# A change to a kernel

A Trainium2 kernel in Tile for eight cores. Each change is traced through the code before it is run; then its result is given, and at the end why.

## The inputs

From the reference program:

~~~python
D_MODEL = 1024
BATCH = 1
SEQ = 512
DEPTH = 2
N_EVEN = (DEPTH + 1) // 2
N_ODD = DEPTH // 2
D_A = D_MODEL // 2
D_B = D_MODEL // 2
CONV_A = 31
CONV_B = 3
D_IN_EVEN = 2 * D_A + 3 * D_B
D_RNN = D_MODEL
RNN_BLOCK = 256
RNN_HEADS = D_RNN // RNN_BLOCK
CONV_C = 4
LRU_C = 8.0
N_EXPERTS = 16
N_EXPERT_GROUPS = 4
EXPERTS_PER_GROUP = N_EXPERTS // N_EXPERT_GROUPS
TOP_K = 2
D_EXPERT = D_MODEL
MOE_BLOCK = 128
LN_EPS = 1e-5
ALPHA = (2.0 * DEPTH) ** 0.25
BETA = (8.0 * DEPTH) ** -0.25
kernel_name = "hybrid_conformer_shortconv_rglru_grouped_moe_deepnorm"
_drawn_inputs = setup_float32
def setup_float32(seed: int = 0) -> dict:
    key = jax.random.key(0)
    ks = jax.random.split(key, 26)
    nrm = lambda k, shape, s: jax.random.normal(k, shape, jnp.float32) * s
    a0 = jax.random.uniform(ks[19], (N_ODD, D_RNN), jnp.float32, 0.9, 0.999)
    s0 = a0 ** (1.0 / LRU_C)
    lam = jnp.log(s0) - jnp.log1p(-s0)
    return {
        "x": nrm(ks[0], (BATCH, SEQ, D_MODEL), 1.0),
        "ln1_g": 1.0 + nrm(ks[1], (DEPTH, D_MODEL), 0.02),
        "ln1_b": nrm(ks[2], (DEPTH, D_MODEL), 0.02),
        "ln2_g": 1.0 + nrm(ks[3], (DEPTH, D_MODEL), 0.02),
        "ln2_b": nrm(ks[4], (DEPTH, D_MODEL), 0.02),
        "even_w_in": nrm(ks[5], (N_EVEN, D_MODEL, D_IN_EVEN), D_MODEL ** -0.5),
        "even_a_dw": nrm(ks[6], (N_EVEN, CONV_A, D_A), CONV_A ** -0.5),
        "even_a_dw_b": nrm(ks[7], (N_EVEN, D_A), 0.02),
        "even_a_ln_g": 1.0 + nrm(ks[8], (N_EVEN, D_A), 0.02),
        "even_a_ln_b": nrm(ks[9], (N_EVEN, D_A), 0.02),
        "even_b_dw": nrm(ks[10], (N_EVEN, CONV_B, D_B), CONV_B ** -0.5),
        "even_w_out": nrm(ks[11], (N_EVEN, D_A + D_B, D_MODEL), BETA * (D_A + D_B) ** -0.5),
        "odd_w_in": nrm(ks[12], (N_ODD, D_MODEL, 2 * D_RNN), D_MODEL ** -0.5),
        "odd_c_dw": nrm(ks[13], (N_ODD, CONV_C, D_RNN), CONV_C ** -0.5),
        "odd_c_dw_b": nrm(ks[14], (N_ODD, D_RNN), 0.02),
        "odd_w_gate_a": nrm(ks[15], (N_ODD, RNN_HEADS, RNN_BLOCK, RNN_BLOCK), RNN_BLOCK ** -0.5),
        "odd_b_gate_a": nrm(ks[16], (N_ODD, RNN_HEADS, RNN_BLOCK), 0.02),
        "odd_w_gate_x": nrm(ks[17], (N_ODD, RNN_HEADS, RNN_BLOCK, RNN_BLOCK), RNN_BLOCK ** -0.5),
        "odd_b_gate_x": nrm(ks[18], (N_ODD, RNN_HEADS, RNN_BLOCK), 0.02),
        "odd_lam": lam,
        "odd_w_out": nrm(ks[20], (N_ODD, D_RNN, D_MODEL), BETA * D_RNN ** -0.5),
        "w_router": nrm(ks[21], (D_MODEL, N_EXPERTS), D_MODEL ** -0.5),
        "b_router": nrm(ks[22], (N_EXPERTS,), 0.01),
        "moe_w1": nrm(ks[23], (DEPTH, N_EXPERTS, D_MODEL, D_EXPERT), D_MODEL ** -0.5),
        "moe_w3": nrm(ks[24], (DEPTH, N_EXPERTS, D_MODEL, D_EXPERT), D_MODEL ** -0.5),
        "moe_w2": nrm(ks[25], (DEPTH, N_EXPERTS, D_EXPERT, D_MODEL), BETA * D_EXPERT ** -0.5),
    }
def setup_float32(seed=0):
    import zlib
    import numpy as np
    out = dict(_drawn_inputs(seed))
    spreads = {}
    factors = {'even_a_ln_g': 3.03, 'even_a_ln_b': 4.335, 'odd_b_gate_a': 32.962, 'odd_b_gate_x': 8.0}
    for name, (base, spread) in spreads.items():
        noise = np.random.default_rng([zlib.crc32(name.encode()), seed]).standard_normal(out[name].shape)
        drawn = base * np.exp(spread * noise) if base else spread * noise
        out[name] = __import__('jax').numpy.asarray(drawn.astype(out[name].dtype))
    for name, factor in factors.items():
        out[name] = (out[name] * factor).astype(out[name].dtype)
    return out
def setup_inputs():
    return {k: jnp.asarray(v).astype(jnp.bfloat16) for k, v in setup_float32(0).items()}
~~~

## The kernel

This version passes the check below.

~~~python
import numpy as np
import ml_dtypes
import concourse.bass as bass
from concourse import mybir
BF = mybir.dt.bfloat16
F32 = mybir.dt.float32
AF = mybir.ActivationFunctionType
ALU = mybir.AluOpType
AX = mybir.AxisListType
GROUP = [list(range(8))]
ALPHA = float((2.0 * 2) ** 0.25)
EPS = 1e-5
P = 128
CAP = 128
IN_W = 289
W0 = 67
OWN = 64
def input_shard_spec():
    c = ("core_a", "core_b", "hbm")
    g = ("core_a", "core_b")
    return {
        "even_a_dw": (None, None, g),
        "even_a_dw_b": (None, g),
        "even_b_dw": (None, None, g),
        "moe_w1": (None, c, None, None),
        "moe_w3": (None, c, None, None),
        "moe_w2": (None, c, None, None),
    }
def _tables():
    eye = np.eye(P, dtype=np.float32)
    tri = (np.arange(P)[:, None] < np.arange(P)[None, :]).astype(np.float32)
    iota = np.broadcast_to(np.arange(P, dtype=np.float32)[None, :], (P, P))
    one = np.ones((P, P), np.float32)
    consts = np.concatenate([eye, 0.5 * eye, one, one / 1024.0, one / 512.0, tri, iota], axis=1)
    core = np.zeros((8, P, 16), np.float32)
    for c in range(8):
        core[c, :, 9] = c % 2
        if c > 0:
            core[c, :, c - 1] = 1.0
            core[c, :, 8] = 1.0
    bf = ml_dtypes.bfloat16
    return consts.astype(bf), core.reshape(8 * P, 16)
def kernel(tc, ins, outs):
    from contextlib import ExitStack
    nc = tc.nc
    with ExitStack() as ctx:
        ctx.enter_context(tc.manual_schedule())
        _body(ctx, tc, nc, ins, outs[0])
def _body(ctx, tc, nc, ins, out):
    pool = ctx.enter_context(tc.sbuf_pool(name="one", bufs=1))
    wpool = ctx.enter_context(tc.sbuf_pool(name="w", bufs=11))
    fpool = ctx.enter_context(tc.sbuf_pool(name="f", bufs=12))
    bpool = ctx.enter_context(tc.sbuf_pool(name="b", bufs=7))
    spool = ctx.enter_context(tc.sbuf_pool(name="s", bufs=2))
    pspool = ctx.enter_context(tc.psum_pool(name="ps", bufs=8))
    def ps(shape=(P, 512), dt=F32):
        return pspool.tile(list(shape), dt, tag="ps", name="ps")
    def ft(shape=(P, 8, W0), dt=F32):
        return fpool.tile(list(shape), dt, tag="f", name="ft")
    def bt(shape=(P, 8, W0)):
        return bpool.tile(list(shape), BF, tag="b", name="bt")
    def small(shape, dt=F32, tag=None):
        return spool.tile(list(shape), dt, tag=tag or "s%d" % int(np.prod(shape[1:])), name="sm")
    def bc(ap, shape, axis=1):
        return ap.unsqueeze(axis).to_broadcast(list(shape))
    consts_np, core_np = _tables()
    consts_d = nc.inline_tensor(consts_np, name="consts_tab")
    core_d = nc.inline_tensor(core_np, name="core_tab")
    x = ins["x"]
    xw_all = wpool.tile([P, 4, 1024], BF, tag="w", name="xw")
    xw, xw2 = xw_all[:, 0:3], xw_all[:, 3]
    winA = wpool.tile([P, 4, 8, P], BF, tag="w", name="winA")
    diagA = wpool.tile([P, 31, P], BF, tag="w", name="diagA")
    xT_all = wpool.tile([P, 8, IN_W + P], BF, tag="w", name="xT")
    xT, winB = xT_all[:, :, 0:IN_W], xT_all[:, :, IN_W:IN_W + P]
    coret = pool.tile([P, 16], F32, name="coret")
    consts = pool.tile([P, 7 * P], BF, name="consts")
    prm = pool.tile([P, P], BF, name="prm")
    adw = pool.tile([P, P], BF, name="adw")
    nc.sync.dma_start(out=adw[0:31, :], in_=ins["even_a_dw"][0])
    nc.scalar.dma_start(out=consts[:], in_=consts_d[:, :])
    ident, half, ones, ones1k, ones512, tri, iota = (consts[:, i * P:(i + 1) * P] for i in range(7))
    nc.sync.dma_start(out=adw[31:34, :], in_=ins["even_b_dw"][0])
    nc.sync.dma_start(out=adw[34:35, :], in_=ins["even_a_dw_b"][:, :])
    sp_pid = nc.sync.partition_id()
    sp_g, sp_h = sp_pid // 2, sp_pid % 2
    act_pid = nc.scalar.partition_id()
    dve_pid = nc.vector.partition_id()
    dve_h, own_h = dve_pid % 2, dve_pid // 4
    nc.sync.dma_start(out=xw[:, 1, :], in_=x[0, bass.ds(sp_h * 256, P), :])
    nc.sync.dma_start(out=xw[:, 2, :], in_=x[0, bass.ds(sp_h * 256 + P, P), :])
    nc.sync.dma_start(out=xw[64:128, 0, :], in_=x[0, bass.ds(((sp_h + 1) % 2) * 256 + 192, 64), :])
    nc.scalar.dma_start(out=coret[:], in_=core_d[bass.ds(act_pid * P, P), :])
    win0 = ins["even_w_in"][0].rearrange("(k p) n -> p k n", p=P)
    wsec = {}
    for i, (nm, c0) in enumerate((("ag", 512), ("av", 0), ("bc", 1536), ("bx", 2048), ("bb", 1024))):
        wsec[nm] = winA[:, i] if i < 4 else winB
        nc.sync.dma_start(out=wsec[nm], in_=win0[:, :, bass.ds(sp_g * P + c0, P)])
    nc.scalar.dma_start(out=xw2[64:128, :], in_=x[0, bass.ds(act_pid * 64, 64), :])
    nc.scalar.dma_start(out=xw2[0:64, :], in_=x[0, bass.ds(((act_pid + 7) % 8) * 64, 64), :])
    row = 0
    prow = {}
    for nm in ("even_a_ln_g", "even_a_ln_b", "ln1_g", "ln1_b", "ln2_g", "ln2_b", "odd_lam"):
        n = int(np.prod(ins[nm].shape)) // P
        prow[nm] = row
        nc.gpsimd.dma_start(out=prm[row:row + n, :], in_=ins[nm][:, :].rearrange("l (k p) -> (l k) p", p=P))
        row += n
    prow["odd_c_dw"] = row
    nc.gpsimd.dma_start(out=prm[row:row + 32, :], in_=ins["odd_c_dw"][0].rearrange("t (k p) -> (t k) p", p=P))
    row += 32
    wr = pool.tile([P, 8, 16], BF, name="wr")
    nc.gpsimd.dma_start(out=wr[:], in_=ins["w_router"][:, :].rearrange("(k p) n -> p k n", p=P))
    brow = pool.tile([1, 3 * 1024 + 16], BF, name="brow")
    nc.gpsimd.dma_start(out=brow[0:1, 3072:3088], in_=ins["b_router"][:].rearrange("(o n) -> o n", o=1))
    nc.gpsimd.dma_start(out=brow[0:1, 0:1024], in_=ins["odd_c_dw_b"][:, :])
    nc.gpsimd.dma_start(out=brow[0:1, 1024:2048], in_=ins["odd_b_gate_a"][:, :, :].rearrange("o h j -> o (h j)"))
    nc.gpsimd.dma_start(out=brow[0:1, 2048:3072], in_=ins["odd_b_gate_x"][:, :, :].rearrange("o h j -> o (h j)"))
    epst = pool.tile([P, 2], F32, name="epst")
    nc.vector.memset(epst[:, 0:1], EPS)
    nc.vector.memset(epst[:, 1:2], 1e-30)
    dmy = pool.tile([P, 2], F32, name="dmy")
    nc.vector.memset(dmy[:], 1.0)
    def table(fn):
        nc.scalar.activation(dmy[:, 0:1], dmy[:, 1:2], fn)
    table(AF.Tanh)
    NSLOT = 11
    pending = []
    state = {"free": NSLOT, "tiles": {}}
    def plan(key, src, c0):
        pending.append((key, src, c0))
    def pump(n, after=None):
        for _ in range(min(n, len(pending))):
            key, src, c0 = pending.pop(0)
            state["free"] -= 1
            assert state["free"] >= 0
            if src is None:
                t = wpool.tile([P, 16, 256], BF, tag="w", name="wg")
                if after is not None:
                    nc.vector.tensor_copy(t[0:1, 0, 0:1], after)
                    nc.vector.tensor_copy(t[0:1, 8, 0:1], after)
                nc.sync.dma_start(out=t[:, 0:8, :], in_=ins["odd_w_gate_a"][0].rearrange("h (k p) j -> p (h k) j", p=P))
                nc.sync.dma_start(out=t[:, 8:16, :], in_=ins["odd_w_gate_x"][0].rearrange("h (k p) j -> p (h k) j", p=P))
            else:
                t = wpool.tile([P, 8, 512], BF, tag="w", name="wt")
                if after is not None:
                    nc.vector.tensor_copy(t[0:1, 0, 0:1], after)
                nc.sync.dma_start(out=t[:], in_=src.rearrange("(k p) n -> p k n", p=P)[:, :, c0:c0 + 512])
            state["tiles"][key] = t
    def wget(key):
        return state["tiles"][key]
    def wfree(n):
        state["free"] += n
    def plan_moe(l):
        for e in range(2):
            w1, w3, w2 = (ins[n][l, e] for n in ("moe_w1", "moe_w3", "moe_w2"))
            for h in range(2):
                plan((l, e, "w1", h), w1, h * 512)
                plan((l, e, "w3", h), w3, h * 512)
            for h in range(2):
                plan((l, e, "w2", h), w2, h * 512)
    state["free"] -= 4
    for h in range(2):
        plan(("wo0", h), ins["even_w_out"][0], h * 512)
    plan_moe(0)
    win1 = ins["odd_w_in"][0]
    for h in range(2):
        plan(("wx", h), win1, 1024 + h * 512)
    plan("wg", None, 0)
    for h in range(2):
        plan(("wy", h), win1, h * 512)
    for h in range(2):
        plan(("wo1", h), ins["odd_w_out"][0], h * 512)
    plan_moe(1)
    pump(4)
    prmT = pool.tile([P, P], F32, name="prmT")
    adwT = pool.tile([P, 35], F32, name="adwT")
    pt = ps((P, 35))
    nc.tensor.matmul(pt[:], lhsT=adw[0:35, :], rhs=ident[0:35, 0:35], start=True, stop=True)
    nc.vector.tensor_copy(adwT[:], pt[:])
    diagB = pool.tile([P, 3, P], BF, name="diagB")
    for k in range(3):
        nc.vector.tensor_scalar(diagB[:, k, :], ident, scalar1=adwT[:, 31 + k:32 + k], scalar2=None, op0=ALU.mult)
    identm = pool.tile([P, P], BF, name="identm")
    for k in range(31):
        col = adwT[:, k:k + 1]
        if k % 3 == 2:
            nc.scalar.activation(diagA[:, k, :], half, AF.Copy, scale=col)
        else:
            nc.vector.tensor_scalar(diagA[:, k, :], half, scalar1=col, scalar2=None, op0=ALU.mult)
    nc.vector.tensor_scalar(identm[:], ident, scalar1=coret[:, 9:10], scalar2=None, op0=ALU.mult)
    def pcol(nm, i):
        return prmT[:, prow[nm] + i:prow[nm] + i + 1]
    def load_prmT():
        pt2 = ps((P, row))
        nc.tensor.matmul(pt2[:], lhsT=prm[0:row, :], rhs=ident[0:row, 0:row], start=True, stop=True)
        nc.vector.tensor_copy(prmT[:, 0:row], pt2[:])
    diagC = pool.tile([P, 32, P], BF, name="diagC")
    def build_diagC():
        for i in range(32):
            nc.gpsimd.tensor_scalar(diagC[:, i, :], ident, scalar1=pcol("odd_c_dw", i), scalar2=None, op0=ALU.mult)
    spl = pool.tile([P, 8], F32, name="spl")
    def softplus():
        lamc = prmT[:, prow["odd_lam"]:prow["odd_lam"] + 8]
        s0, s1 = small((P, 8), tag="sp0"), small((P, 8), tag="sp1")
        nc.vector.tensor_scalar(s0[:], lamc, scalar1=-1.0, scalar2=None, op0=ALU.mult)
        nc.vector.tensor_tensor(s1[:], s0[:], lamc, op=ALU.max)
        nc.vector.tensor_scalar(s0[:], s0[:], scalar1=0.0, scalar2=None, op0=ALU.max)
        nc.scalar.activation(s1[:], s1[:], AF.Exp, scale=-1.0)
        nc.scalar.activation(s1[:], s1[:], AF.Ln, bias=1.0)
        nc.vector.tensor_tensor(spl[:], s0[:], s1[:], op=ALU.add)
        nc.vector.tensor_scalar(spl[:], spl[:], scalar1=-4.0, scalar2=None, op0=ALU.mult)
    def stats_tail(pm, n):
        mean = small((P, n), tag="st0")
        msq = small((P, n), tag="st1")
        nc.scalar.activation(msq[:], pm[:, 0, :], AF.Square)
        nc.vector.tensor_copy(mean[:], pm[:, 0, :])
        var = small((P, n), tag="st2")
        nc.vector.scalar_tensor_tensor(var[:], in0=pm[:, 1, :], scalar=EPS, in1=msq[:], op0=ALU.add, op1=ALU.subtract)
        std = small((P, n), tag="st3")
        nc.scalar.activation(std[:], var[:], AF.Sqrt)
        return mean, std
    def normalize(z, y, pm, nk, n):
        mean, std = stats_tail(pm, n)
        nc.vector.tensor_tensor(z[:], y[:], bc(mean[:], (P, nk, n)), op=ALU.subtract)
        rstd = small((P, n), tag="st4")
        nc.vector.reciprocal(rstd[:], std[:])
        return rstd
    def layer_norm(xb, halves, off, n, poff, g, b, l, then):
        y, ysq, ybf = ft((P, 8, n)), bt((P, 8, n)), bt((P, 8, n))
        pm = ps((P, 2, n))
        sls = [slice(h * 4, h * 4 + 4) for h in range(2)]
        for h, sl in enumerate(sls):
            nc.vector.scalar_tensor_tensor(y[:, sl, :], in0=xb[:, sl, off:off + n], scalar=ALPHA,
                                           in1=halves[h][:, :, poff:poff + n], op0=ALU.mult, op1=ALU.add)
            nc.scalar.activation(ysq[:, sl, :], y[:, sl, :], AF.Square)
            nc.vector.tensor_copy(ybf[:, sl, :], y[:, sl, :])
        for r, src in enumerate((ybf, ysq)):
            for k in range(8):
                nc.tensor.matmul(pm[:, r, :], lhsT=ones1k, rhs=src[:, k, :], start=(k == 0), stop=(k == 7))
        z, o = ft((P, 8, n)), ft((P, 8, n))
        rstd = normalize(z, y, pm, 8, n)
        then()
        for h, sl in enumerate(sls):
            nc.vector.tensor_tensor(z[:, sl, :], z[:, sl, :], bc(rstd[:], (P, 4, n)), op=ALU.mult)
            for k in range(h * 4, h * 4 + 4):
                gg, bb = pcol(g, l * 8 + k), pcol(b, l * 8 + k)
                if k in (0, 1, 4):
                    nc.scalar.activation(o[:, k, :], z[:, k, :], AF.Identity, scale=gg, bias=bb)
                else:
                    nc.vector.tensor_scalar(o[:, k, :], z[:, k, :], scalar1=gg, scalar2=bb, op0=ALU.mult, op1=ALU.add)
        return o
    every = pool.tile([P, 4, 1024], BF, name="every")
    everyg = pool.tile([P, 4, 16], BF, name="everyg")
    AGPAT = "R (p a) f -> S (R p) a f"
    AGSZ = {"p": 16, "a": 4}
    wrf = pool.tile([P, 8, 16], F32, name="wrf")
    def to_tokens(src_bf, off):
        pt = ps((64, 1024), BF)
        for k in range(8):
            nc.tensor.transpose(pt[:, k * P:(k + 1) * P], src_bf[:, k, off:off + 64], ident)
        return pt
    def route_logits(xf, off):
        pl = ps((64, 16))
        for k in range(8):
            nc.tensor.matmul(pl[:], lhsT=xf[:, k, off:off + 64], rhs=wrf[:, k, :], start=(k == 0), stop=False)
        nc.tensor.matmul(pl[:], lhsT=ones[0:1, 0:64], rhs=brow[0:1, 3072:3088], start=False, stop=True)
        return pl
    def route(pl):
        nmx = small((64, 1), tag="r1")
        nc.vector.tensor_reduce(nmx[:], pl[:], axis=AX.X, op=ALU.max, negate=True)
        e = small((64, 4, 4), tag="r16a")
        nc.scalar.activation(e[:].rearrange("p a b -> p (a b)"), pl[:], AF.Exp, bias=nmx[:])
        m1 = small((64, 4), tag="r4a")
        nc.vector.tensor_reduce(m1[:], e[:], axis=AX.X, op=ALU.max)
        eq = small((64, 4, 4), tag="r16b")
        m1b = bc(m1[:], (64, 4, 4), 2)
        nc.vector.tensor_tensor(eq[:], e[:], m1b, op=ALU.is_equal)
        e2 = small((64, 4, 4), tag="r16c")
        nc.vector.scalar_tensor_tensor(e2[:], in0=eq[:], scalar=-4.0, in1=e[:], op0=ALU.mult, op1=ALU.add)
        m2 = small((64, 4), tag="r4b")
        nc.vector.tensor_reduce(m2[:], e2[:], axis=AX.X, op=ALU.max)
        gs = small((64, 4), tag="r4c")
        nc.vector.tensor_tensor(gs[:], m1[:], m2[:], op=ALU.add)
        gm = small((64, 1), tag="r1b")
        nc.vector.tensor_reduce(gm[:], gs[:], axis=AX.X, op=ALU.max)
        rg = small((64, 1), tag="r1c")
        nc.vector.reciprocal(rg[:], gm[:])
        gsel = small((64, 4), tag="r4d")
        nc.vector.tensor_scalar(gsel[:], gs[:], scalar1=gm[:], scalar2=rg[:], op0=ALU.is_equal, op1=ALU.mult)
        ge = small((64, 4, 4), tag="r16d")
        nc.vector.tensor_tensor(ge[:], e[:], bc(m2[:], (64, 4, 4), 2), op=ALU.is_ge)
        nc.vector.tensor_tensor(ge[:], ge[:], e[:], op=ALU.mult)
        gmine = small((64, 16), BF, tag="gm")
        nc.vector.tensor_tensor(gmine[:].rearrange("p (a b) -> p a b", a=4), ge[:], bc(gsel[:], (64, 4, 4), 2), op=ALU.mult)
        return gmine
    def gather_tokens(xf, off):
        pl = route_logits(xf, off)
        hi = bt((P, 8, 64))
        for h in range(2):
            nc.vector.tensor_copy(hi[:, h * 4:h * 4 + 4, :], xf[:, h * 4:h * 4 + 4, off:off + 64])
        pt = to_tokens(hi, 0)
        gmine = route(pl)
        mine = small((64, 1024), BF, tag="mine")
        nc.scalar.copy(mine[:, 0:512], pt[:, 0:512])
        nc.scalar.copy(mine[:, 512:1024], pt[:, 512:1024])
        table(AF.Silu)
        with tc.collective(replica_groups=GROUP, shared_outs=[every[:], everyg[:]], sems=2) as cc:
            s0, s1 = cc.sems
            i0 = cc.remote_dma_broadcast_einops(every[:], mine[:], remote_sem=s0, repeat=AGPAT, sizes=AGSZ)
            i1 = cc.remote_dma_broadcast_einops(everyg[:], gmine[:], remote_sem=s1, repeat=AGPAT, sizes=AGSZ)
            cc.wait_inc(s0, i0, acquire=[every[:]])
            cc.wait_inc(s1, i1, acquire=[everyg[:]])
    a2a_src = pool.tile([P, 2, 8, 4, W0], BF, name="a2a_src")
    a2a_dst = pool.tile([P, 2, 8, 4 * W0], BF, name="a2a_dst")
    nc.gpsimd.memset(a2a_src[:, :, 0], 0.0)
    def moe(l, npump):
        g2 = small((P, 4, 2), tag="g2")
        nc.vector.tensor_copy(g2[:], everyg[:, :, bass.ds(dve_pid * 2, 2)])
        m2 = small((P, 4, 2), BF, tag="m2")
        mf = small((P, 4, 2), tag="mf")
        nc.vector.tensor_scalar(mf[:], g2[:], scalar1=0.0, scalar2=None, op0=ALU.is_gt)
        nc.vector.tensor_copy(m2[:], mf[:])
        pp = ps((P, 4, 2))
        nc.tensor.matmul(pp[:], lhsT=tri, rhs=m2[:], start=True, stop=False)
        for s in (1, 2, 3):
            nc.tensor.matmul(pp[:, s:4, :], lhsT=ones, rhs=m2[:, 0:4 - s, :], start=False, stop=(s == 3))
        pos = small((P, 4, 2), tag="pos")
        nc.vector.tensor_copy(pos[:], pp[:])
        gbf = small((P, 4, 2), BF, tag="gbf")
        pms = []
        for e in range(2):
            pm = small((P, 4, CAP), BF, tag="pm")
            for a in range(4):
                nc.vector.tensor_scalar(pm[:, a, :], iota[:, 0:CAP], scalar1=pos[:, a, e:e + 1], scalar2=mf[:, a, e:e + 1],
                                        op0=ALU.is_equal, op1=ALU.mult)
            pms.append(pm)
        nc.vector.tensor_copy(gbf[:], g2[:])
        xgs, pts, ys, gsls = [], [], [], []
        for e in range(2):
            pm = pms[e]
            xg = bt((P, 8, CAP))
            for h in range(2):
                pg = ps((P, 4, CAP))
                for k in range(4):
                    for a in range(4):
                        nc.tensor.matmul(pg[:, k, :], lhsT=every[:, a, (h * 4 + k) * P:(h * 4 + k + 1) * P], rhs=pm[:, a, :],
                                         start=(a == 0), stop=(a == 3))
                if h == 0:
                    nc.vector.tensor_copy(xg[:, 0:4, :], pg[:])
                else:
                    nc.scalar.copy(xg[:, 4:8, :], pg[:])
            xgs.append(xg)
        for e in range(2):
            pm = pms[e]
            ptp = ps((P, 4, P), BF)
            for a in range(4):
                nc.tensor.transpose(ptp[:, a, :], pm[:, a, :], ident)
            pt = small((P, P, 4), BF, tag="pt")
            nc.vector.tensor_copy(pt[:].rearrange("s q a -> s a q"), ptp[:])
            pts.append(pt)
            pgt = ps((P, 1))
            for a in range(4):
                nc.tensor.matmul(pgt[:], lhsT=pm[:, a, :], rhs=gbf[:, a, e:e + 1], start=(a == 0), stop=(a == 3))
            gsl = small((P, 1), tag="gsl")
            nc.vector.tensor_copy(gsl[:], pgt[:])
            gsls.append(gsl)
        for e in range(2):
            xg, gsl = xgs[e], gsls[e]
            hT = bt((P, 8, CAP))
            for h in range(2):
                p1, p3 = ps((P, 4, CAP)), ps((P, 4, CAP))
                for pt_, wt in ((p1, wget((l, e, "w1", h))), (p3, wget((l, e, "w3", h)))):
                    for j in range(4):
                        for k in range(8):
                            nc.tensor.matmul(pt_[:, j, :], lhsT=wt[:, k, j * P:(j + 1) * P], rhs=xg[:, k, :],
                                             start=(k == 0), stop=(k == 7))
                wfree(2)
                pump(npump.get((e, h), 0))
                sl = ft((P, 4, CAP))
                nc.scalar.activation(sl[:], p1[:], AF.Silu)
                nc.vector.tensor_tensor(hT[:, h * 4:h * 4 + 4, :], sl[:], p3[:], op=ALU.mult)
            if e == 1:
                table(AF.Sqrt)
            y = small((P, 1024), BF, tag="y")
            pys = [ps((P, 512)), ps((P, 512))]
            for kk in range(2):
                for h in range(2):
                    for k in range(kk * 4, kk * 4 + 4):
                        nc.tensor.matmul(pys[h][:], lhsT=hT[:, k, :], rhs=wget((l, e, "w2", h))[:, k, :], start=(k == 0), stop=(k == 7))
            wfree(2)
            nc.vector.tensor_scalar(y[:, 0:512], pys[0][:], scalar1=gsl[:], scalar2=None, op0=ALU.mult)
            nc.scalar.activation(y[:, 512:1024], pys[1][:], AF.Copy, scale=gsl[:])
            ys.append(y)
        pcs = {}
        def combine(k, e):
            if e == 0:
                pcs[k] = ps((P, 512))
            nc.tensor.matmul(pcs[k][:], lhsT=ys[e][:, k * P:(k + 1) * P], rhs=pts[e][:].rearrange("s q a -> s (q a)"),
                             start=(e == 0), stop=(e == 1))
        for k in range(4):
            combine(k, 0)
        for h in range(2):
            for k in range(h * 4, h * 4 + 4):
                if h:
                    combine(k, 0)
                combine(k, 1)
                pv = pcs[k][:].rearrange("p (s t) -> p s t", t=64)
                if k % 2 == 0:
                    nc.vector.tensor_copy(a2a_src[:, h, :, k - h * 4, 3:W0], pv)
                else:
                    nc.scalar.copy(a2a_src[:, h, :, k - h * 4, 3:W0], pv)
            if l == 0:
                nc.vector.tensor_copy(a2a_src[:, h, 1:8, :, 0:3], a2a_src[:, h, 0:7, :, 64:67])
        with tc.collective(replica_groups=GROUP, shared_outs=[a2a_dst[:]], sems=2) as cc:
            incs = [cc.remote_dma_broadcast_einops(a2a_dst[:, h], a2a_src[:, h].rearrange("p s k t -> p s (k t)"),
                                                   remote_sem=cc.sems[h], rearrange="R p S f -> S p R f") for h in range(2)]
            for h in range(2):
                cc.wait_inc(cc.sems[h], incs[h], acquire=[a2a_dst[:, h]])
        halves = []
        for h in range(2):
            pr = ps((P, 4, W0))
            for r in range(8):
                nc.tensor.matmul(pr[:], lhsT=ident, rhs=a2a_dst[:, h, r, :].rearrange("p (k t) -> p k t", t=W0),
                                 start=(r == 0), stop=(r == 7))
            halves.append(pr)
        pump(npump.get("sum", 0), after=a2a_dst[0:1, 1, 0, 0:1])
        return halves
    for k in range(8):
        px = ps((P, IN_W))
        for i, c0, n, rhs in ((1, 33, P, ident), (2, 33 + P, P, ident), (0, 0, 33, identm[:, 95:128])):
            nc.tensor.matmul(px[:, c0:c0 + n], lhsT=xw[64 * (i == 0):P, i, k * P:(k + 1) * P], rhs=rhs[64 * (i == 0):P, :], start=True, stop=True)
        if k % 2 == 0:
            nc.vector.tensor_copy(xT[:, k, :], px[:])
        else:
            nc.scalar.copy(xT[:, k, :], px[:])
    def section(nm):
        pu = ps((P, IN_W))
        for k in range(8):
            nc.tensor.matmul(pu[:], lhsT=wsec[nm][:, k, :], rhs=xT[:, k, :], start=(k == 0), stop=(k == 7))
        return pu
    def windows(ap2d, off):
        v = ap2d[:, off:off + W0]
        return bass.AP(v.tensor, v.offset, [list(v.ap[0]), [64, 4], [1, W0]])
    m_src = pool.tile([P, 8, 2, W0], BF, name="m_src")
    m_dst = pool.tile([P, 8, 2 * W0], BF, name="m_dst")
    nc.gpsimd.memset(m_src[:], 0.0)
    pag = section("ag")
    tg = ft((P, IN_W))
    nc.scalar.activation(tg[:], pag[:], AF.Tanh, scale=0.5)
    pav = section("av")
    a2 = pool.tile([P, IN_W], BF, name="a2")
    nc.vector.scalar_tensor_tensor(a2[:], in0=tg[:], scalar=1.0, in1=pav[:], op0=ALU.add, op1=ALU.mult)
    pbc = section("bc")
    bcs = ft((P, IN_W))
    nc.scalar.copy(bcs[:], pbc[:])
    pbx = section("bx")
    bp = pool.tile([P, IN_W], BF, name="bp")
    nc.vector.tensor_tensor(bp[:], bcs[:], pbx[:], op=ALU.mult)
    pbb = section("bb")
    load_prmT()
    nc.vector.tensor_copy(wrf[:], wr[:])
    pcb = ps((P, 4, W0))
    for k in range(3):
        nc.tensor.matmul(pcb[:], lhsT=diagB[:, k, :], rhs=windows(bp, 28 + k), start=(k == 0), stop=(k == 2))
    cb = ft((P, 4, W0))
    nc.scalar.copy(cb[:], pcb[:])
    bbo = bt((P, 4, W0))
    nc.vector.tensor_tensor(bbo[:], cb[:], windows(pbb, 30), op=ALU.mult)
    nc.vector.tensor_copy(m_src[:, bass.ds(dve_h * 4, 4), 1, :], bbo[:])
    table(AF.Sqrt)
    pa = ps((P, 4, W0))
    for k in range(31):
        nc.tensor.matmul(pa[:], lhsT=diagA[:, k, :], rhs=windows(a2, k), start=(k == 0), stop=(k == 30))
    wfree(4)
    nc.vector.tensor_scalar(m_src[:, bass.ds(dve_h * 4, 4), 0, :], pa[:], scalar1=adwT[:, 34:35], scalar2=None, op0=ALU.add)
    with tc.collective(replica_groups=GROUP, shared_outs=[m_dst[:]], sems=1) as cc:
        (s0,) = cc.sems
        i0 = cc.remote_dma_broadcast_einops(m_dst[:], m_src[:].rearrange("p s k t -> p s (k t)"), remote_sem=s0,
                                            rearrange="R p S f -> S p R f")
        cc.wait_inc(s0, i0, acquire=[m_dst[:]])
    xo = pool.tile([P, 8, W0], BF, name="xo")
    for h in range(2):
        px = ps((P, 4, W0))
        for k in range(4):
            kk = h * 4 + k
            nc.tensor.matmul(px[:, k, :], lhsT=xw2[:, kk * P:(kk + 1) * P], rhs=ident[:, 61:128], start=True, stop=True)
        nc.scalar.copy(xo[:, h * 4:h * 4 + 4, :], px[:])
    build_diagC()
    cat = pool.tile([P, 8, W0], BF, name="cat")
    md = m_dst[:].rearrange("p (g h) (k t) -> p h k g t", h=2, k=2)
    araw = bt((P, 4, W0))
    nc.vector.tensor_copy(araw[:], md[:, bass.ds(own_h, 1), 0].rearrange("p o g t -> p (o g) t"))
    nc.vector.tensor_copy(cat[:, 4:8, :], md[:, bass.ds(own_h, 1), 1].rearrange("p o g t -> p (o g) t"))
    pump(5, after=m_dst[0:1, 0, 0:1])
    asq = bt((P, 4, W0))
    nc.scalar.activation(asq[:], araw[:], AF.Square)
    pm = ps((P, 2, W0))
    for r, src in enumerate((araw, asq)):
        for k in range(4):
            nc.tensor.matmul(pm[:, r, :], lhsT=ones512, rhs=src[:, k, :], start=(k == 0), stop=(k == 3))
    za = ft((P, 4, W0))
    rstd = normalize(za, araw, pm, 4, W0)
    table(AF.Silu)
    nc.vector.tensor_tensor(za[:], za[:], bc(rstd[:], (P, 4, W0)), op=ALU.mult)
    for j in range(4):
        nc.scalar.activation(cat[:, j, :], za[:, j, :], AF.Silu, scale=pcol("even_a_ln_g", j), bias=pcol("even_a_ln_b", j))
    table(AF.Sqrt)
    halves = []
    for h in range(2):
        po = ps((P, 4, W0))
        for j in range(4):
            for i, k in enumerate((4, 5, 6, 7, 0, 1, 2, 3)):
                nc.tensor.matmul(po[:, j, :], lhsT=wget(("wo0", h))[:, k, j * P:(j + 1) * P], rhs=cat[:, k, :], start=(i == 0), stop=(i == 7))
        wfree(1)
        halves.append(po)
    x1 = layer_norm(xo, halves, 0, W0, 0, "ln1_g", "ln1_b", 0, lambda: table(AF.Exp))
    gather_tokens(x1, 3)
    pump(4, after=every[0:1, 0, 0:1])
    softplus()
    table(AF.Silu)
    halves = moe(0, {(0, 0): 2, (0, 1): 1, "sum": 5})
    x2 = layer_norm(x1, halves, 0, W0, 0, "ln2_g", "ln2_b", 0, lambda: table(AF.Tanh))
    x2b = bt((P, 8, W0))
    for h in range(2):
        sl = slice(h * 4, h * 4 + 4)
        nc.vector.tensor_copy(x2b[:, sl, 3:W0], x2[:, sl, 3:W0])
        nc.vector.tensor_scalar(x2b[:, sl, 0:3], x2[:, sl, 0:3], scalar1=coret[:, 8:9], scalar2=None, op0=ALU.mult)
    HS = (P, 4, OWN)
    xr, xcb = bt((P, 8, W0)), bt((P, 8, OWN))
    xcf, la, av, th, a2v, ix, bv, hl, ac, gl, y2 = (ft((P, 8, OWN)) for _ in range(11))
    a0 = pool.tile([P, 8, OWN], F32, name="a0")
    nc.gpsimd.memset(a0[:], 0.0)
    py = ps((P, 8, OWN))
    cmine = pool.tile([P, 16], F32, name="cmine")
    fl = "p k t -> p (k t)"
    def project(h):
        pu = ps((P, 4, W0))
        for j in range(4):
            for k in range(8):
                nc.tensor.matmul(pu[:, j, :], lhsT=wget(("wx", h))[:, k, j * P:(j + 1) * P], rhs=x2b[:, k, :], start=(k == 0), stop=(k == 7))
        wfree(1)
        nc.scalar.copy(xr[:, h * 4:h * 4 + 4, :], pu[:])
    def gates(h):
        sl = slice(h * 4, h * 4 + 4)
        pc = ps(HS)
        for j in range(4):
            jj = h * 4 + j
            for k in range(4):
                nc.tensor.matmul(pc[:, j, :], lhsT=diagC[:, k * 8 + jj, :], rhs=xr[:, jj, k:k + OWN], start=(k == 0), stop=False)
            nc.tensor.matmul(pc[:, j, :], lhsT=brow[0:1, jj * P:(jj + 1) * P], rhs=ones[0:1, 0:OWN], start=False, stop=True)
        nc.vector.tensor_copy(xcb[:, sl, :], pc[:])
        nc.scalar.copy(xcf[:, sl, :], pc[:])
        out_ = []
        for gi in range(2):
            pg = ps(HS)
            for hd in range(2):
                for jt in range(2):
                    j = hd * 2 + jt
                    for kt in range(2):
                        c = h * 4 + hd * 2 + kt
                        nc.tensor.matmul(pg[:, j, :], lhsT=wget("wg")[:, gi * 8 + c, jt * P:(jt + 1) * P], rhs=xcb[:, c, :],
                                         start=(kt == 0), stop=False)
                    o = 1024 + gi * 1024 + (h * 4 + j) * P
                    nc.tensor.matmul(pg[:, j, :], lhsT=brow[0:1, o:o + P], rhs=ones[0:1, 0:OWN], start=False, stop=True)
            out_.append(pg)
        return out_
    def branch_y(h):
        for j in range(4):
            for k in range(8):
                nc.tensor.matmul(py[:, h * 4 + j, :], lhsT=wget(("wy", h))[:, k, j * P:(j + 1) * P], rhs=x2b[:, k, 3:W0], start=(k == 0), stop=(k == 7))
        wfree(1)
    def recur1(h, pg):
        sl = slice(h * 4, h * 4 + 4)
        nc.scalar.activation(th[:, sl, :], pg[0][:], AF.Tanh, scale=0.5)
        nc.scalar.activation(ix[:, sl, :], pg[1][:], AF.Tanh, scale=0.5)
        nc.vector.scalar_tensor_tensor(la[:, sl, :], in0=th[:, sl, :], scalar=1.0, in1=bc(spl[:, sl], HS, 2), op0=ALU.add, op1=ALU.mult)
        nc.scalar.activation(th[:, sl, :], la[:, sl, :], AF.Tanh, scale=-1.0)
        nc.scalar.activation(av[:, sl, :], la[:, sl, :], AF.Exp)
        nc.scalar.activation(a2v[:, sl, :], av[:, sl, :], AF.Square)
        nc.vector.scalar_tensor_tensor(ix[:, sl, :], in0=ix[:, sl, :], scalar=1.0, in1=xcf[:, sl, :], op0=ALU.add, op1=ALU.mult)
        nc.vector.tensor_copy(a0[:, sl, 0:1], av[:, sl, 0:1])
        nc.vector.scalar_tensor_tensor(th[:, sl, :], in0=a2v[:, sl, :], scalar=1.0, in1=th[:, sl, :], op0=ALU.add, op1=ALU.mult)
        nc.vector.memset(av[:, sl, 0:1], 0.0)
    def recur2(h):
        sl = slice(h * 4, h * 4 + 4)
        nc.scalar.activation(th[:, sl, :], th[:, sl, :], AF.Sqrt, scale=0.25, bias=epst[:, 1:2])
        nc.vector.tensor_tensor_scan(ac[:, sl, :].rearrange(fl), av[:, sl, :].rearrange(fl), a0[:, sl, :].rearrange(fl), initial=0.0,
                                     op0=ALU.mult, op1=ALU.add)
        nc.vector.tensor_tensor(bv[:, sl, :], ix[:, sl, :], th[:, sl, :], op=ALU.mult)
        nc.vector.tensor_tensor_scan(hl[:, sl, :].rearrange(fl), av[:, sl, :].rearrange(fl), bv[:, sl, :].rearrange(fl), initial=0.0,
                                     op0=ALU.mult, op1=ALU.add)
        nc.vector.tensor_copy(cmine[:, h * 4:h * 4 + 4], ac[:, sl, OWN - 1])
        nc.vector.tensor_copy(cmine[:, 8 + h * 4:12 + h * 4], hl[:, sl, OWN - 1])
    project(0)
    project(1)
    pg0 = gates(0)
    recur1(0, pg0)
    pg1 = gates(1)
    wfree(1)
    recur1(1, pg1)
    branch_y(0)
    branch_y(1)
    table(AF.Sqrt)
    recur2(0)
    recur2(1)
    call = pool.tile([P, 8, 16], F32, name="call")
    with tc.collective(replica_groups=GROUP, shared_outs=[call[:]], sems=1) as cc:
        (s0_,) = cc.sems
        i0 = cc.remote_dma_broadcast_einops(call[:], cmine[:], remote_sem=s0_, repeat="R p f -> S p R f")
        cc.wait_inc(s0_, i0, acquire=[call[:]])
    nc.scalar.activation(y2[:], py[:], AF.Square)
    table(AF.Tanh)
    nc.vector.tensor_scalar(y2[:], y2[:], scalar1=0.044715, scalar2=1.0, op0=ALU.mult, op1=ALU.add)
    nc.vector.tensor_tensor(y2[:], y2[:], py[:], op=ALU.mult)
    nc.scalar.activation(y2[:], y2[:], AF.Tanh, scale=0.7978845608028654)
    table(AF.Sqrt)
    nc.vector.scalar_tensor_tensor(gl[:], in0=y2[:], scalar=1.0, in1=py[:], op0=ALU.add, op1=ALU.mult)
    ca, ch = small((P, 8, 8), tag="ca"), small((P, 8, 8), tag="ch")
    nc.vector.tensor_copy(ca[:].rearrange("p k r -> p r k"), call[:, :, 0:8])
    nc.vector.memset(ca[:, :, 0:1], 0.0)
    nc.vector.tensor_copy(ch[:].rearrange("p k r -> p r k"), call[:, :, 8:16])
    cs = small((P, 8, 8), tag="cs")
    nc.vector.tensor_tensor_scan(cs[:].rearrange(fl), ca[:].rearrange(fl), ch[:].rearrange(fl), initial=0.0, op0=ALU.mult, op1=ALU.add)
    nc.vector.tensor_tensor(cs[:], cs[:], bc(coret[:, 0:8], (P, 8, 8)), op=ALU.mult)
    hin = small((P, 8), tag="hin")
    nc.vector.tensor_reduce(hin[:], cs[:], axis=AX.X, op=ALU.add)
    ob = bt((P, 8, OWN))
    for h in range(2):
        sl = slice(h * 4, h * 4 + 4)
        for k in range(h * 4, h * 4 + 4):
            nc.vector.scalar_tensor_tensor(hl[:, k, :], in0=ac[:, k, :], scalar=hin[:, k:k + 1], in1=hl[:, k, :], op0=ALU.mult, op1=ALU.add)
        nc.vector.scalar_tensor_tensor(ob[:, sl, :], in0=gl[:, sl, :], scalar=0.5, in1=hl[:, sl, :], op0=ALU.mult, op1=ALU.mult)
    pump(6, after=call[0:1, 0, 0:1])
    halves = [ps((P, 4, OWN)), ps((P, 4, OWN))]
    for h in range(2):
        for j in range(4):
            for k in range(8):
                nc.tensor.matmul(halves[h][:, j, :], lhsT=wget(("wo1", h))[:, k, j * P:(j + 1) * P], rhs=ob[:, k, :], start=(k == 0), stop=(k == 7))
        wfree(1)
    x3 = layer_norm(x2, halves, 3, OWN, 0, "ln1_g", "ln1_b", 1, lambda: table(AF.Exp))
    gather_tokens(x3, 0)
    pump(5, after=every[0:1, 0, 0:1])
    halves = moe(1, {(0, 0): 1})
    x4 = layer_norm(x3, halves, 0, OWN, 3, "ln2_g", "ln2_b", 1, lambda: None)
    x4b = bt((P, 8, OWN))
    for h in range(2):
        nc.vector.tensor_copy(x4b[:, h * 4:h * 4 + 4, :], x4[:, h * 4:h * 4 + 4, :])
    pt = to_tokens(x4b, 0)
    mine = small((64, 1024), BF, tag="mine")
    nc.vector.tensor_copy(mine[:, 0:512], pt[:, 0:512])
    nc.scalar.copy(mine[:, 512:1024], pt[:, 512:1024])
    fin = pool.tile([P, 4, 1024], BF, name="fin")
    with tc.collective(replica_groups=GROUP, shared_outs=[fin[:]], sems=1) as cc:
        (s0_,) = cc.sems
        i0 = cc.remote_dma_broadcast_einops(fin[:], mine[:], remote_sem=s0_, repeat=AGPAT, sizes=AGSZ)
        cc.wait_inc(s0_, i0, acquire=[fin[:]])
    nc.sync.dma_start(out=out[0].rearrange("(q a) f -> q a f", a=4), in_=fin[:])
~~~

## The check

Each version is built for the chip and then run in the instruction-level simulator with its race detector on. The run must end, and the outputs must be finite and agree with the reference within bounds. A version can fail by a data race, a semaphore race, a deadlock, NaN or inf, wrong values, a read of memory that it has not written, or a refusal by the build. The simulator fills memory that was never written with NaN and refuses most reads of bytes that still belong to an earlier tile. Tile gives a tile its slot at its first write; tiles of one tag take their slots in the order in which the code first writes them, while other ready work may be reordered; a deadlock over slots is found when the kernel is built. The race detector takes semaphore waits and drains, with what follows from them, as order. Queue order serves between TensorE's matmuls and transposes, except in the row-tile case below; on another engine it does not order a compute instruction's write after an earlier compute instruction's read, whatever the distance. It also counts as data races, when nothing orders them, two engines on one PSUM bank and 32-partition quadrant, reads included; two matmuls from different row tiles of one tiling mode into one bank and quadrant; and two Pool instructions in which different Q7 cores both read or both write the same 16 partitions, the cores being counted from each operand's start partition. A wait on an engine's compute instruction covers its earlier compute instructions. Most reads of SBUF or PSUM bytes last written under another tensor's name are refused, padding included.

## Change 1, to the kernel above

~~~diff
--- before.py
+++ after.py
@@ -52,7 +52,11 @@
     fpool = ctx.enter_context(tc.sbuf_pool(name="f", bufs=12))
     bpool = ctx.enter_context(tc.sbuf_pool(name="b", bufs=7))
     spool = ctx.enter_context(tc.sbuf_pool(name="s", bufs=2))
-    pspool = ctx.enter_context(tc.psum_pool(name="ps", bufs=8))
+    pspool = ctx.enter_context(tc.psum_pool(name="ps", bufs=4))
+    fxpool = ctx.enter_context(tc.psum_pool(name="fx", bufs=1))
+    fx = [fxpool.tile([P, 512], F32, name="fx%d" % i) for i in range(4)]
+    for i in range(4):
+        nc.vector.memset(fx[i][:], 0.0)
     def ps(shape=(P, 512), dt=F32):
         return pspool.tile(list(shape), dt, tag="ps", name="ps")
     def ft(shape=(P, 8, W0), dt=F32):
@@ -71,8 +75,8 @@
     xw, xw2 = xw_all[:, 0:3], xw_all[:, 3]
     winA = wpool.tile([P, 4, 8, P], BF, tag="w", name="winA")
     diagA = wpool.tile([P, 31, P], BF, tag="w", name="diagA")
-    xT_all = wpool.tile([P, 8, IN_W + P], BF, tag="w", name="xT")
-    xT, winB = xT_all[:, :, 0:IN_W], xT_all[:, :, IN_W:IN_W + P]
+    xT = wpool.tile([P, 8, IN_W], BF, tag="w", name="xT")
+    winB = spool.tile([P, 8, P], BF, tag="mine", name="winB")
     coret = pool.tile([P, 16], F32, name="coret")
     consts = pool.tile([P, 7 * P], BF, name="consts")
     prm = pool.tile([P, P], BF, name="prm")
@@ -94,7 +98,7 @@
     win0 = ins["even_w_in"][0].rearrange("(k p) n -> p k n", p=P)
     wsec = {}
     for i, (nm, c0) in enumerate((("ag", 512), ("av", 0), ("bc", 1536), ("bx", 2048), ("bb", 1024))):
-        wsec[nm] = winA[:, i] if i < 4 else winB
+        wsec[nm] = winA[:, i] if i < 4 else winB[:]
         nc.sync.dma_start(out=wsec[nm], in_=win0[:, :, bass.ds(sp_g * P + c0, P)])
     nc.scalar.dma_start(out=xw2[64:128, :], in_=x[0, bass.ds(act_pid * 64, 64), :])
     nc.scalar.dma_start(out=xw2[0:64, :], in_=x[0, bass.ds(((act_pid + 7) % 8) * 64, 64), :])
@@ -303,6 +307,8 @@
         mine = small((64, 1024), BF, tag="mine")
         nc.scalar.copy(mine[:, 0:512], pt[:, 0:512])
         nc.scalar.copy(mine[:, 512:1024], pt[:, 512:1024])
+        if off:
+            softplus()
         table(AF.Silu)
         with tc.collective(replica_groups=GROUP, shared_outs=[every[:], everyg[:]], sems=2) as cc:
             s0, s1 = cc.sems
@@ -324,8 +330,13 @@
         nc.tensor.matmul(pp[:], lhsT=tri, rhs=m2[:], start=True, stop=False)
         for s in (1, 2, 3):
             nc.tensor.matmul(pp[:, s:4, :], lhsT=ones, rhs=m2[:, 0:4 - s, :], start=False, stop=(s == 3))
+        pn = ps((P, 2))
+        for a in range(4):
+            nc.tensor.matmul(pn[:], lhsT=ones, rhs=m2[:, a, :], start=(a == 0), stop=(a == 3))
         pos = small((P, 4, 2), tag="pos")
         nc.vector.tensor_copy(pos[:], pp[:])
+        cnt = small((P, 2), mybir.dt.int32, tag="cnt")
+        nc.vector.tensor_scalar(cnt[:], pn[:], scalar1=8.0, scalar2=float(CAP), op0=ALU.max, op1=ALU.min)
         gbf = small((P, 4, 2), BF, tag="gbf")
         pms = []
         for e in range(2):
@@ -335,6 +346,10 @@
                                         op0=ALU.is_equal, op1=ALU.mult)
             pms.append(pm)
         nc.vector.tensor_copy(gbf[:], g2[:])
+        for e in range(2):
+            n_e = nc.tensor.value_load(cnt[0:1, e:e + 1], min_val=8, max_val=CAP)
+            nc.tensor.move_shape([nc.tensor.shape_register(e)], [[(1, n_e)]])
+        nreg = [nc.tensor.shape_register(e) for e in range(2)]
         xgs, pts, ys, gsls = [], [], [], []
         for e in range(2):
             pm = pms[e]
@@ -368,17 +383,18 @@
             xg, gsl = xgs[e], gsls[e]
             hT = bt((P, 8, CAP))
             for h in range(2):
-                p1, p3 = ps((P, 4, CAP)), ps((P, 4, CAP))
+                p1, p3 = (fx[2 * h + i][:].rearrange("p (j t) -> p j t", t=CAP) for i in range(2))
                 for pt_, wt in ((p1, wget((l, e, "w1", h))), (p3, wget((l, e, "w3", h)))):
                     for j in range(4):
                         for k in range(8):
-                            nc.tensor.matmul(pt_[:, j, :], lhsT=wt[:, k, j * P:(j + 1) * P], rhs=xg[:, k, :],
+                            nc.tensor.matmul(pt_[:, j, :].shape_from_register(nreg[e]), lhsT=wt[:, k, j * P:(j + 1) * P],
+                                             rhs=xg[:, k, :].shape_from_register(nreg[e]),
                                              start=(k == 0), stop=(k == 7))
                 wfree(2)
                 pump(npump.get((e, h), 0))
                 sl = ft((P, 4, CAP))
-                nc.scalar.activation(sl[:], p1[:], AF.Silu)
-                nc.vector.tensor_tensor(hT[:, h * 4:h * 4 + 4, :], sl[:], p3[:], op=ALU.mult)
+                nc.scalar.activation(sl[:], p1, AF.Silu)
+                nc.vector.tensor_tensor(hT[:, h * 4:h * 4 + 4, :], sl[:], p3, op=ALU.mult)
             if e == 1:
                 table(AF.Sqrt)
             y = small((P, 1024), BF, tag="y")
@@ -394,7 +410,7 @@
         pcs = {}
         def combine(k, e):
             if e == 0:
-                pcs[k] = ps((P, 512))
+                pcs[k] = fx[k] if k < 4 else ps((P, 512))
             nc.tensor.matmul(pcs[k][:], lhsT=ys[e][:, k * P:(k + 1) * P], rhs=pts[e][:].rearrange("s q a -> s (q a)"),
                              start=(e == 0), stop=(e == 1))
         for k in range(4):
@@ -516,9 +532,7 @@
     x1 = layer_norm(xo, halves, 0, W0, 0, "ln1_g", "ln1_b", 0, lambda: table(AF.Exp))
     gather_tokens(x1, 3)
     pump(4, after=every[0:1, 0, 0:1])
-    softplus()
-    table(AF.Silu)
-    halves = moe(0, {(0, 0): 2, (0, 1): 1, "sum": 5})
+    halves = moe(0, {(0, 0): 2, (0, 1): 2, (1, 0): 2, "sum": 6})
     x2 = layer_norm(x1, halves, 0, W0, 0, "ln2_g", "ln2_b", 0, lambda: table(AF.Tanh))
     x2b = bt((P, 8, W0))
     for h in range(2):
@@ -530,7 +544,7 @@
     xcf, la, av, th, a2v, ix, bv, hl, ac, gl, y2 = (ft((P, 8, OWN)) for _ in range(11))
     a0 = pool.tile([P, 8, OWN], F32, name="a0")
     nc.gpsimd.memset(a0[:], 0.0)
-    py = ps((P, 8, OWN))
+    py = fx[0][:].rearrange("p (k t) -> p k t", t=OWN)
     cmine = pool.tile([P, 16], F32, name="cmine")
     fl = "p k t -> p (k t)"
     def project(h):
@@ -593,6 +607,7 @@
         nc.vector.tensor_copy(cmine[:, 8 + h * 4:12 + h * 4], hl[:, sl, OWN - 1])
     project(0)
     project(1)
+    pump(2)
     pg0 = gates(0)
     recur1(0, pg0)
     pg1 = gates(1)
@@ -608,13 +623,13 @@
         (s0_,) = cc.sems
         i0 = cc.remote_dma_broadcast_einops(call[:], cmine[:], remote_sem=s0_, repeat="R p f -> S p R f")
         cc.wait_inc(s0_, i0, acquire=[call[:]])
-    nc.scalar.activation(y2[:], py[:], AF.Square)
+    nc.scalar.activation(y2[:], py, AF.Square)
     table(AF.Tanh)
     nc.vector.tensor_scalar(y2[:], y2[:], scalar1=0.044715, scalar2=1.0, op0=ALU.mult, op1=ALU.add)
-    nc.vector.tensor_tensor(y2[:], y2[:], py[:], op=ALU.mult)
+    nc.vector.tensor_tensor(y2[:], y2[:], py, op=ALU.mult)
     nc.scalar.activation(y2[:], y2[:], AF.Tanh, scale=0.7978845608028654)
     table(AF.Sqrt)
-    nc.vector.scalar_tensor_tensor(gl[:], in0=y2[:], scalar=1.0, in1=py[:], op0=ALU.add, op1=ALU.mult)
+    nc.vector.scalar_tensor_tensor(gl[:], in0=y2[:], scalar=1.0, in1=py, op0=ALU.add, op1=ALU.mult)
     ca, ch = small((P, 8, 8), tag="ca"), small((P, 8, 8), tag="ch")
     nc.vector.tensor_copy(ca[:].rearrange("p k r -> p r k"), call[:, :, 0:8])
     nc.vector.memset(ca[:, :, 0:1], 0.0)
@@ -630,7 +645,7 @@
         for k in range(h * 4, h * 4 + 4):
             nc.vector.scalar_tensor_tensor(hl[:, k, :], in0=ac[:, k, :], scalar=hin[:, k:k + 1], in1=hl[:, k, :], op0=ALU.mult, op1=ALU.add)
         nc.vector.scalar_tensor_tensor(ob[:, sl, :], in0=gl[:, sl, :], scalar=0.5, in1=hl[:, sl, :], op0=ALU.mult, op1=ALU.mult)
-    pump(6, after=call[0:1, 0, 0:1])
+    pump(3, after=call[0:1, 0, 0:1])
     halves = [ps((P, 4, OWN)), ps((P, 4, OWN))]
     for h in range(2):
         for j in range(4):
@@ -639,7 +654,7 @@
         wfree(1)
     x3 = layer_norm(x2, halves, 3, OWN, 0, "ln1_g", "ln1_b", 1, lambda: table(AF.Exp))
     gather_tokens(x3, 0)
-    pump(5, after=every[0:1, 0, 0:1])
+    pump(2, after=every[0:1, 0, 0:1])
     halves = moe(1, {(0, 0): 1})
     x4 = layer_norm(x3, halves, 0, OWN, 3, "ln2_g", "ln2_b", 1, lambda: None)
     x4b = bt((P, 8, OWN))
~~~

### Trace

1. The hunks in order:
   - `ps` drops to 4 bufs; `fx0..fx3` (4 x 2 KiB PSUM) are added and memset.
   - `xT` shrinks to `[P, 8, IN_W]`; `winB` moves to `spool` tag `mine`; its `wsec` entry becomes `winB[:]`.
   - `softplus()` moves into `gather_tokens` when `off` is nonzero; the old call and one `table(AF.Silu)` go.
   - `moe` gains `pn`, `cnt` (int32), `value_load`, `move_shape` and two shape registers on TensorE.
   - `p1, p3` become views of `fx`; w1/w3 matmuls take their column count from a register; `pcs[0..3]` are `fx`; `py` is `fx[0]`.
   - Pump counts change in `moe(0)`, after `project(1)`, after `call` and after the second gather.

2. PSUM space. `ps` 4 banks and `fx` 4 banks make 8 x 2 KiB, the whole 16 KiB. Are the four `fx` tiles separate under `bufs=1`? Each is given its own `name`, and no shared tag is passed; `pool` likewise holds many named tiles at `bufs=1`. The default tag is the variable name, and a comprehension has none, so this relies on the given name serving as the tag. That stays a small uncertainty; nothing printed contradicts it.

3. Can four `ps` slots deadlock?
   - Start: `pbb` stays live across `pt2` and `pcb`, making 3.
   - `layer_norm`: two halves and `pm`, 3; then `pl` and `pt` in the gather.
   - `moe`: `pp` and `pn` are copied out by DVE before `pg` needs more slots; `pys` take 2; `pcs[4..7]` open one at a time, each evacuated in its own trip; `pr` takes 2.
   - `gates(0)`: `pc` plus two `pg`. `gates(1)` needs three more; `pg0` is drained by the two Tanh activations in `recur1(0)`, written before it. `py` has moved to `fx[0]`.
   
   Every wait is for a reader earlier in program order, so no cycle forms.

4. SBUF total. Tag `w` stays at 8192 B (`xw_all` 4*1024*2), so 11 slots are 90112. `f` is 12*2144 = 25728, `b` is 7*2048 = 14336. The `one` tiles add to about 63104. The `s` tags sum to about 8844 B, doubled 17688. Together about 210968 B against about 208 KiB. Padding small tiles to 32 B adds about 0.8 KiB. `winB` is 8*128*2 = 2048 B, the size `mine` already had, so only `cnt` grows the total, by 64 B at most when padded. It fits, with about 1 KiB left.

5. `winB` in tag `mine`. Its first write is the sync DMA, slot one; the first gather's `mine` takes slot two; the second gather's `mine` needs `winB` released, and its last reader is `section("bb")`, long before. All 128 partitions and 1024 columns are written by the DMA. `xT` is fully written by the eight `px` copies. Closed.

6. Does the later first write of `xT` upset the `w` slots? The order is now `xw`, `winA`, four pumped weights, `diagA`, `xT`: 8 of 11. `pump(5)` takes three empty slots and two freed ones. In a strict ring, the later `pump(4)` would demand the slot of `(0,0,"w1",0)` before `moe`; the former order (`xT` third, `diagA` eighth) would have demanded it too, on its fourth tile. Tile allocates from a pool of free slots, so the released `diagA`/`xT` slots serve.

7. Pump accounting, `free` by hand: 7 after setup; `pump(4)` 3; `wfree(4)` 7; `pump(5)` 2; two `wfree(1)` 4; `pump(4)` 0, with 13 tiles loaded. In `moe(0)`:
   - (0,0) +2 -2 = 0, 15 loaded, so all twelve layer-0 expert tiles are issued.
   - (0,1) +2 -2 = 0, 17, through `wg`. The e=0 w2 gives 2.
   - (1,0) +2 -2 = 2, 19, both `wy`.
   - (1,1) 4; w2 6; `sum` -6 = 0, 25.
   
   `project` twice gives 2, `pump(2)` 0, 27. `wg` and `wy` give 3, `pump(3)` 0, 30. `wo1` gives 2, `pump(2)` 0, 32. `moe(1)` (0,0) +2 -1 loads the 33rd. The assert holds, and every `wget` key was pumped before its use. Each pump that needs a freed slot follows the matmuls that release it, so for its slot a waiting sync DMA, or a DVE `after` copy, depends only on earlier TensorE work. Closed.

8. The count. `pn` sums `m2[:, a, :]` through `ones` over a = 0..3, so every partition holds each expert's token count, exact in fp32. `cnt` clamps it to 8..128 and converts an integral value to int32 in SBUF. VectorE has one PSUM input. Partition 0 is read by `value_load`, with bounds equal to the clamp. `cnt` has a tag of its own, two slots, two uses.

9. Shape registers. `[[(1, n_e)]]` gives step 1, count n_e. The output `pt_[:, j, :]` and `rhs=xg[:, k, :]` are both unit-step over 128 columns; n_e <= 128 stays inside each. The stationary operand keeps its fixed shape. Could layer 1's `move_shape` alter layer 0's matmuls? It stands later in the same TensorE stream, after those matmuls have been taken by the sequencer with their operands. The Trainium skill mentions shape registers only for DMA and does not say whether a matmul takes one; the printed lines show a builder method for it. This remains the chief unknown.

10. Columns n_e..127 of `fx`. ACT reads all of `p1`, DVE all of `p3`. First use: zeros from `nc.vector.memset(fx[i][:], 0.0)`. For e=1: e=0's products. Layer 1: `combine` results or `py`, all finite and all written under the same tile. Do stale values reach the output? Stale `hT` columns make stale `y` rows at slots >= count; `gsl` there sums `pm` columns that are zero, so 0 * finite = 0, and `pts` rows there are zero as well. When the count is below 8 the extra columns come from zero `xg` columns. Closed as harmless.

11. Accumulation. The Trainium skill's PSUM page says a first matmul clears bits over the whole bank and data survives. Groups j = 0..3 run one after another in each bank, each with its own `start`, over the same n_e columns for all eight k, so accumulation is right and earlier j columns keep their data.

12. Bank conflicts. `p1` and `p3` lie in different banks. e=1's matmuls into `fx[0]`, `fx[1]` reuse banks read by ACT and DVE for e=0: the tile keeps one name, so Tile records write-after-read. `combine(k, 0)` follows the e=1 reads the same way. `py` in `fx[0]` follows the evacuation of `pcs[0]`. The ACT Square and DVE reads of `py` are chained through `y2`, and layer 1's first write waits on `gl`. Every DVE instruction here takes one PSUM tensor. Closed.

13. `softplus()`. `off` is 3 in layer 0 and 0 in layer 1, so it runs once. `prmT` was filled by `load_prmT()`; `spl` is read in `recur1` afterwards. `table(AF.Silu)` follows inside the gather, and tables affect no value. Closed.

14. Weighing. No certain fault was found. The riskiest access is the full-width read of `p1`/`p3` after a partial dynamic write; the `memset` of `fx` under the same names closes it, and the zero `gsl` closes its values. What is left is builder behaviour: register-shaped matmul operands and the default tag. The forecast is a pass; a build refusal is the next likeliest result.

Verdict before the run: it passes the check (chance of passing: 80 in 100).

### Result

The version passed the check.

## Why change 1 passed

A near version read memory that it had not written, or went out of bounds:

~~~text
concourse.bass_interp.WorkerFailure: Worker process crashed during simulation: 1 (exit code 1), 2 (exit code 1), 3 (exit code 1), 4 (exit code 1), 5 (exit code 1), 6 (exit code 1), 7 (exit code 1), 8 (exit code 1)
Worker 1 raised RuntimeError: Attempt to read data for psum tensor ps_834 (id: 44) accessed memory that's potentially conflicting with
- ps_732 (line 57, id: 36)
(The other workers' errors are in this exception's `raised`, and on stderr.)
~~~

From that version to this one:

~~~diff
--- before.py
+++ after.py
@@ -53,5 +53,9 @@
     bpool = ctx.enter_context(tc.sbuf_pool(name="b", bufs=7))
     spool = ctx.enter_context(tc.sbuf_pool(name="s", bufs=2))
-    pspool = ctx.enter_context(tc.psum_pool(name="ps", bufs=8))
+    pspool = ctx.enter_context(tc.psum_pool(name="ps", bufs=4))
+    fxpool = ctx.enter_context(tc.psum_pool(name="fx", bufs=1))
+    fx = [fxpool.tile([P, 512], F32, name="fx%d" % i) for i in range(4)]
+    for i in range(4):
+        nc.vector.memset(fx[i][:], 0.0)
     def ps(shape=(P, 512), dt=F32):
         return pspool.tile(list(shape), dt, tag="ps", name="ps")
@@ -173,6 +177,4 @@
     plan_moe(1)
     pump(4)
-    for _ in range(8):
-        nc.vector.memset(ps()[:], 0.0)
     prmT = pool.tile([P, P], F32, name="prmT")
     adwT = pool.tile([P, 35], F32, name="adwT")
@@ -382,5 +384,5 @@
             hT = bt((P, 8, CAP))
             for h in range(2):
-                p1, p3 = ps((P, 4, CAP)), ps((P, 4, CAP))
+                p1, p3 = (fx[2 * h + i][:].rearrange("p (j t) -> p j t", t=CAP) for i in range(2))
                 for pt_, wt in ((p1, wget((l, e, "w1", h))), (p3, wget((l, e, "w3", h)))):
                     for j in range(4):
@@ -392,6 +394,6 @@
                 pump(npump.get((e, h), 0))
                 sl = ft((P, 4, CAP))
-                nc.scalar.activation(sl[:], p1[:], AF.Silu)
-                nc.vector.tensor_tensor(hT[:, h * 4:h * 4 + 4, :], sl[:], p3[:], op=ALU.mult)
+                nc.scalar.activation(sl[:], p1, AF.Silu)
+                nc.vector.tensor_tensor(hT[:, h * 4:h * 4 + 4, :], sl[:], p3, op=ALU.mult)
             if e == 1:
                 table(AF.Sqrt)
@@ -409,5 +411,5 @@
         def combine(k, e):
             if e == 0:
-                pcs[k] = ps((P, 512))
+                pcs[k] = fx[k] if k < 4 else ps((P, 512))
             nc.tensor.matmul(pcs[k][:], lhsT=ys[e][:, k * P:(k + 1) * P], rhs=pts[e][:].rearrange("s q a -> s (q a)"),
                              start=(e == 0), stop=(e == 1))
@@ -543,5 +545,5 @@
     a0 = pool.tile([P, 8, OWN], F32, name="a0")
     nc.gpsimd.memset(a0[:], 0.0)
-    py = ps((P, 8, OWN))
+    py = fx[0][:].rearrange("p (k t) -> p k t", t=OWN)
     cmine = pool.tile([P, 16], F32, name="cmine")
     fl = "p k t -> p (k t)"
@@ -622,11 +624,11 @@
         i0 = cc.remote_dma_broadcast_einops(call[:], cmine[:], remote_sem=s0_, repeat="R p f -> S p R f")
         cc.wait_inc(s0_, i0, acquire=[call[:]])
-    nc.scalar.activation(y2[:], py[:], AF.Square)
+    nc.scalar.activation(y2[:], py, AF.Square)
     table(AF.Tanh)
     nc.vector.tensor_scalar(y2[:], y2[:], scalar1=0.044715, scalar2=1.0, op0=ALU.mult, op1=ALU.add)
-    nc.vector.tensor_tensor(y2[:], y2[:], py[:], op=ALU.mult)
+    nc.vector.tensor_tensor(y2[:], y2[:], py, op=ALU.mult)
     nc.scalar.activation(y2[:], y2[:], AF.Tanh, scale=0.7978845608028654)
     table(AF.Sqrt)
-    nc.vector.scalar_tensor_tensor(gl[:], in0=y2[:], scalar=1.0, in1=py[:], op0=ALU.add, op1=ALU.mult)
+    nc.vector.scalar_tensor_tensor(gl[:], in0=y2[:], scalar=1.0, in1=py, op0=ALU.add, op1=ALU.mult)
     ca, ch = small((P, 8, 8), tag="ca"), small((P, 8, 8), tag="ch")
     nc.vector.tensor_copy(ca[:].rearrange("p k r -> p r k"), call[:, :, 0:8])
~~~

The easiest place to break was the read of `p1` and `p3`. The w1/w3 matmuls write only n_e of 128 columns per j, while `nc.scalar.activation(sl[:], p1, AF.Silu)` and the multiply with `p3` read all 128. The untouched columns must hold bytes written under the same tensor's name.

`fx` gives that: four tiles made once, filled by `nc.vector.memset(fx[i][:], 0.0)`, and reused under the same names by `p1`/`p3`, `pcs[0..3]` and `py`. Any leftover column is therefore a zero or an older finite value of that tile. Unused rows of `y` are multiplied by a zero `gsl`, so these values reach no output.

The near version also zeroed every bank, with eight `nc.vector.memset(ps()[:], 0.0)`, but then took `p1, p3 = ps((P, 4, CAP)), ps((P, 4, CAP))`. Each `ps()` call is a new tensor, so the leftover columns belonged to an earlier one. The message says this: reading `ps_834` touched memory conflicting with `ps_732`. The message names no instruction, but `p1` and `p3` are the only `ps` tiles of that version that are read wider than they are written. The rule, from the check, is that most reads of bytes last written under another tensor's name are refused.

On a chip. No chip run of this version is shown, and a pass in the simulator leaves that open.

The trace in hindsight. The forecast was right. Step 10 decided it: the memset and "all written under the same tile".

Step 4's claim "only `cnt` grows the total" holds: `winB` is 2048 B, like `mine`. Step 7's counts recount correctly: 15, 17, 19, 25, 27, 30, 32, 33 tiles.

Step 11's "over the same n_e columns for all eight k, so accumulation is right" holds, since the register does not change between those matmuls. 

Steps 2 and 9 rested on guesses about the default tag and register-shaped operands; the pass shows that the build accepts both. Step 6 assumed a free-slot pool; the build found no slot deadlock.

To carry over. When a matmul's column count comes from a register but its PSUM output is read at full width, check that the unwritten columns were last written under that same tile's name and that their values are cancelled later; zeroing the bank through another tile does not serve.
